# A change to a kernel

A Trainium2 kernel in raw Bass for eight cores. Each change is traced through the code before it is run; then its result is given, and at the end why.

## The inputs

From the reference program:

~~~python
D_MODEL = 2048
BATCH = 8
SEQ = 2048
DEPTH = 1
HEAD_DIM = 128
N_HEADS_SB = 8
N_HEADS_FOX = 8
D_SB = N_HEADS_SB * HEAD_DIM
D_FOX = N_HEADS_FOX * HEAD_DIM
D_FF = -(-8 * D_MODEL // (3 * 256)) * 256
Q_BLOCK = 128
RMS_EPS = 1e-6
SPLIT_SIZES = (D_SB, D_SB, D_SB, D_FOX, D_FOX, D_FOX, N_HEADS_FOX, D_MODEL, D_MODEL)
SPLIT_POINTS = (D_SB, 2 * D_SB, 3 * D_SB,
                3 * D_SB + D_FOX, 3 * D_SB + 2 * D_FOX, 3 * D_SB + 3 * D_FOX,
                3 * D_SB + 3 * D_FOX + N_HEADS_FOX,
                3 * D_SB + 3 * D_FOX + N_HEADS_FOX + D_MODEL)
D_IN = 3 * D_SB + 3 * D_FOX + N_HEADS_FOX + 2 * D_MODEL
kernel_name = "hybrid_stickbreak_forgetting_gated_block"
def setup_inputs(seed: int = 0) -> dict:
    key = jax.random.key(seed)
    ks = jax.random.split(key, 14)
    f32 = jnp.float32
    def dense(k, fan_in, fan_out):
        return jax.random.normal(k, (DEPTH, fan_in, fan_out), f32) * (fan_in ** -0.5)
    def gain(k):
        return 1.0 + 0.02 * jax.random.normal(k, (DEPTH, D_MODEL), f32)
    return {
        "x": jax.random.normal(ks[0], (BATCH, SEQ, D_MODEL), f32),
        "norm_mix_pre": gain(ks[1]),
        "norm_mix_post": gain(ks[2]),
        "w_in": dense(ks[3], D_MODEL, D_IN),
        "b_forget": 3.0 + 0.1 * jax.random.normal(ks[4], (DEPTH, N_HEADS_FOX), f32),
        "w_branch_sb": dense(ks[5], D_SB, D_MODEL),
        "w_branch_fox": dense(ks[6], D_FOX, D_MODEL),
        "w_out": dense(ks[7], D_MODEL, D_MODEL),
        "norm_ffn_pre": gain(ks[8]),
        "norm_ffn_post": gain(ks[9]),
        "w_ffn_gate": dense(ks[10], D_MODEL, D_FF),
        "w_ffn_up": dense(ks[11], D_MODEL, D_FF),
        "w_ffn_down": dense(ks[12], D_FF, D_MODEL),
    }
~~~

## The kernel

This version passes the check below. Parts that the changes do not touch are left out, as marked.

~~~python
import numpy as np
import ml_dtypes
from contextlib import ExitStack
import concourse.bass as bass
import concourse.mybir as mybir
from concourse.bass_utils import run_bass_kernel_spmd
F32 = mybir.dt.float32
BF16 = mybir.dt.bfloat16
AF = mybir.ActivationFunctionType
ALU = mybir.AluOpType
D = 2048
S = 2048
NH = 8
DH = 128
DFF = 5632
DIN = 10248
KC = D // 128
HK = KC // 2
FC = DFF // 128
NB = S // 128
NCH = S // 512
# ... lines 22 to 27 left out
class Res:
    __slots__ = ("name", "w", "rs")
    def __init__(self, name):
        self.name = name
        self.w = None
        self.rs = {}
# ... lines 34 to 38 left out
class Eng:
    def __init__(self, kb, name):
        self.kb = kb
# ... lines 42 to 47 left out
    def wait(self, ev):
        sem, val = ev
        if self.waited.get(sem, 0) >= val:
            return
        self.prog.append(("w", sem, val))
        self.waited[sem] = val
    def tick(self):
        if self.count >= EPOCH:
            self.sem = self.kb.new_sem("e_" + self.name)
            self.own_sems.add(self.sem)
# ... lines 58 to 60 left out
    def replay(self, eng):
        regs = {}
        for it in self.prog:
            if it[0] == "w":
                eng.wait_ge(it[1], it[2])
            else:
                _, calls, sem, inc = it
# ... lines 68 to 78 left out
class KB:
# ... lines 80 to 88 left out
    def new_sem(self, name):
        self.nsem += 1
        return self.stack.enter_context(self.nc.semaphore(f"{name}_{self.nsem}"))
    def dsem(self, name):
        return DSem(self.new_sem("d_" + name))
# ... lines 94 to 114 left out
    def op(self, E, meth, kw, reads=(), writes=()):
        return self.group(E, [(meth, kw)], reads, writes)
    def group(self, E, calls, reads=(), writes=()):
        for ev in self._deps(reads, writes):
            if E is self.pe and ev[0] in E.own_sems:
                continue
            E.wait(ev)
# ... lines 122 to 125 left out
    def dma(self, Q, ds, out, in_, reads=(), writes=()):
        return self.dma_multi(Q, ds, [(out, in_)], reads, writes)
    def dma_t(self, Q, ds, out, in_, reads=(), writes=()):
        for ev in self._deps(reads, writes):
            Q.wait(ev)
        Q.prog.append(("o", [("dma_start_transpose", dict(out=out, in_=in_))], ds.sem, 16))
# ... lines 132 to 135 left out
    def dma_multi(self, Q, ds, pairs, reads=(), writes=()):
        for ev in self._deps(reads, writes):
            Q.wait(ev)
        Q.prog.append(("o", [("dma_start", dict(out=o, in_=i)) for o, i in pairs], ds.sem, 16))
# ... lines 140 to 143 left out
class Alloc:
# ... lines 145 to 152 left out
    def kill(self, res):
        keep = []
        for it in self.live:
            (self.dead if it[2] is res else keep).append(it)
        self.live = keep
# ... lines 158 to 169 left out
class Filler:
    def __init__(self, items, total):
        self.items = list(items)
        self.n = len(self.items)
        self.total = max(1e-9, total)
        self.done = 0.0
    def tick(self, w=1.0):
        self.done += w
        want = self.n * min(1.0, self.done / self.total)
        while self.items and self.n - len(self.items) < want - 1e-9:
            self.items.pop(0)()
    def flush(self):
        while self.items:
            self.items.pop(0)()
class Slot:
    def __init__(self, kb, name, shape, dtype, off, dma=False, parts=0):
        nbytes = int(np.prod(shape[1:])) * (2 if dtype == BF16 else 4)
        assert off % 64 == 0 and off >= Alloc.BASE and off + nbytes <= Alloc.LIMIT, (name, off, nbytes)
        al = kb.al
        al.n += 1
        self.kb = kb
        self.name = name
        self.off = off
        self.end = off + nbytes
        self.t = kb.nc.alloc_sbuf_tensor_at(f"{name}_{al.n}", shape, dtype, offset=off)
        self.rp = [Res(f"{name}_{i}") for i in range(max(1, parts))]
        for r in self.rp:
            al.register(off, self.end, r)
        self.r = self.rp[0]
        self.ds = kb.dsem(name) if dma else None
    def kill(self):
        for r in self.rp:
            self.kb.al.kill(r)
class Seq:
    def __init__(self, off, end):
        self.off = off
        self.end = end
    def take(self, nbytes):
        o = self.off
        self.off = (o + nbytes + 63) // 64 * 64
        assert self.off <= self.end, (self.off, self.end)
        return o
def build_nc(debug=None, upto=99):
    nc = bass.Bass("TRN2", target_bir_lowering=False)
    G = {}
    G["xC"] = nc.dram_tensor("xC", [NCH, 128, KC, 512], F32, kind="ExternalInput").ap()
    G["wqkv_t"] = nc.dram_tensor("wqkv_t", [48, 128, KC, 128], F32, kind="ExternalInput").ap()
    G["wf_t"] = nc.dram_tensor("wf_t", [128, KC, 8], F32, kind="ExternalInput").ap()
    G["wg_t"] = nc.dram_tensor("wg_t", [32, 128, KC, 128], F32, kind="ExternalInput").ap()
    G["wb_t"] = nc.dram_tensor("wb_t", [KC, 128, 2 * NH, 128], F32, kind="ExternalInput").ap()
    G["wo_t"] = nc.dram_tensor("wo_t", [KC, 128, KC, 128], F32, kind="ExternalInput").ap()
    G["wfg_t"] = nc.dram_tensor("wfg_t", [FC, 128, KC, 128], F32, kind="ExternalInput").ap()
    G["wfu_t"] = nc.dram_tensor("wfu_t", [FC, 128, KC, 128], F32, kind="ExternalInput").ap()
    G["wfd_t"] = nc.dram_tensor("wfd_t", [KC, 128, FC, 128], F32, kind="ExternalInput").ap()
    G["gains_d"] = nc.dram_tensor("gains", [128, 4 * KC], F32, kind="ExternalInput").ap()
    G["bf_d"] = nc.dram_tensor("bfg", [128, 128], F32, kind="ExternalInput").ap()
    G["cbf_d"] = nc.dram_tensor("cbf", [128, 7 * 128], BF16, kind="ExternalInput").ap()
    G["cf_d"] = nc.dram_tensor("cf32", [128, 2 * 128], F32, kind="ExternalInput").ap()
    G["outT"] = nc.dram_tensor("outT", [D, S], F32, kind="ExternalOutput").ap()
    G["OTs"] = nc.dram_tensor("OTs", [2 * NH, DH, S], BF16).ap()
    G["sigs"] = nc.dram_tensor("sigs", [2 * KC, 128, S], BF16).ap()
# ... lines 231 to 236 stand in the diff
        kb = KB(nc, top)
        kb.al = Alloc(nc)
        banks = []
        pairs = []
        for i in range(4):
            t = top.enter_context(nc.psum_tensor(f"ps{i}", [128, 1024], F32))
            pairs.append(t)
            banks.append((t[:, 0:512], Res(f"ps{2 * i}")))
            banks.append((t[:, 512:1024], Res(f"ps{2 * i + 1}")))
        G["zview"] = [pairs[1], pairs[2]]
        _emit(nc, kb, banks, G, upto)
        with nc.Block() as block:
            @block.sync
            def _(e):
                kb.sp.replay(e)
            @block.tensor
            def _(e):
                kb.pe.replay(e)
            @block.scalar
            def _(e):
                kb.act.replay(e)
            @block.vector
            def _(e):
                kb.dve.replay(e)
            @block.gpsimd
            def _(e):
                kb.pool.replay(e)
    return nc
def interleave(a, b):
# ... lines 266 to 268 left out
    for i, x in enumerate(a):
        out.append(x)
        want = (i + 1) * m // max(1, n)
        while j < want:
            out.append(b[j])
            j += 1
    out += b[j:]
    return out
def _emit(nc, kb, banks, G, upto):
    PE, ACT, DVE, POOL, SP = kb.pe, kb.act, kb.dve, kb.pool, kb.sp
    al = kb.al
    xC = G["xC"]
    wqkv_t, wf_t, wg_t, wb_t, wo_t = G["wqkv_t"], G["wf_t"], G["wg_t"], G["wb_t"], G["wo_t"]
# ... lines 282 to 287 stand in the diff
    cbf = Slot(kb, "cbf", [128, 7 * 128], BF16, mem.take(1792), dma=True)
    cf = Slot(kb, "cf", [128, 2 * 128], F32, mem.take(1024), dma=True)
    gains = Slot(kb, "gains", [128, 4 * KC], F32, mem.take(256), dma=True)
    bfg = Slot(kb, "bfg", [128, 128], F32, mem.take(512), dma=True)
    o_bias = mem.take(2048)
    o_u = mem.take(65536)
    o_qkv = mem.take(24576)
    o_vt = mem.take(4096)
# ... lines 296 to 301 left out
    o_wt = mem.take(32768)
# ... lines 303 to 305 left out
    kb.dma(SP, cbf.ds, cbf.t[:, :], cbf_d, writes=[cbf.r])
    kb.dma(SP, cf.ds, cf.t[:, :], cf_d, writes=[cf.r])
    kb.dma(SP, gains.ds, gains.t[:, :], gains_d, writes=[gains.r])
    kb.dma(SP, bfg.ds, bfg.t[:, :], bf_d, writes=[bfg.r])
    ones_bf = cbf.t[:, 0:128]
    mincl_bf = cbf.t[:, 512:640]
    tri_f = cf.t[:, 0:128]
    ones_f = cf.t[:, 128:256]
    def rstd_of(bank, dst_ap, dst_r, tmp):
        bt, br = bank
        kb.op(DVE, "tensor_scalar", dict(out=tmp.t[:, 0:512], in0=bt[:, :], scalar1=1.0 / D, scalar2=EPS,
                                         op0=ALU.mult, op1=ALU.add), writes=[br, tmp.r])
        kb.op(ACT, "activation", dict(out=tmp.t[:, 0:512], in_=tmp.t[:, 0:512], func=AF.Ln), writes=[tmp.r])
# ... lines 319 to 325 stand in the diff
    sgst = [Slot(kb, f"sgst{i}", [128, 512], BF16, o_sg + 1024 * i, dma=True) for i in range(3)]
    OT_res = [[Res(f"OT{hh}_{c}") for c in range(NCH)] for hh in range(2 * NH)]
    sig_res = [Res(f"sig{g}") for g in range(2 * KC)]
    qkv = []
    for par in range(2):
        o = o_qkv + 12288 * par
        q_ = Slot(kb, f"qT{par}", [128, S], BF16, o, parts=NCH)
        k_ = Slot(kb, f"kT{par}", [128, S], BF16, o + 4096, parts=NCH)
        v_ = Slot(kb, f"V{par}", [128, NB, 128], BF16, o + 8192, parts=NCH)
        vds = [kb.dsem(f"v{par}_{c}") for c in range(NCH)]
        qkv.append((q_, k_, v_, vds))
    VT = [Slot(kb, f"VT{i}", [128, 512], BF16, o_vt + 1024 * i) for i in range(2)]
    Ost = [Slot(kb, f"Ost{i}", [128, 512], BF16, o_vt + 2048 + 1024 * i, dma=True) for i in range(2)]
    cnt = {"p": 0, "o": 0, "vt": 0, "sg": 0}
    pb = [banks[0], banks[1]]
    def load_tile(n):
        if n >= 6 * NH:
            return
        hh = heads[n // 3]
        br, h = divmod(hh, NH)
        j = (1, 0, 2)[n % 3]
        sl = wring[n % 5]
        kb.dma(POOL, sl.ds, sl.t[:, :, :], wqkv_t[br * 24 + j * 8 + h], writes=[sl.r])
    def proj_parts(i):
        hh = heads[i]
        wk, wq, wv = [wring[(3 * i + j) % 5] for j in range(3)]
        qT, kT, V, vds = qkv[i % 2]
        rev = hh < NH
        def tile_items(wsl, tc, evict):
            st_ = {}
            def part(q):
                if q == 0:
                    st_["b"] = pb[cnt["p"] % 2]
                    cnt["p"] += 1
                bt, br_ = st_["b"]
# ... lines 361 to 367 stand in the diff
        def span(tc):
            return slice(S - 512 * (tc + 1), S - 512 * tc) if rev else slice(512 * tc, 512 * (tc + 1))
        def into(dst, tc, sc, flip):
            def evict(bt, br_):
                o_ = dst.t[:, span(tc)] if flip else dst.t[:, 512 * tc:512 * (tc + 1)]
                if flip and rev:
                    o_ = o_[:, ::-1]
                kb.op(ACT, "activation", dict(out=o_, in_=bt[:, :], func=AF.Copy, scale=sc),
                      writes=[br_, dst.rp[tc]])
            return evict
        def into_v(tc):
            def evict(bt, br_):
# ... lines 380 to 382 left out
                kb.op(ACT, "activation", dict(out=o_, in_=bt[:, :], func=AF.Copy), writes=[br_, vt.r])
                b0 = span(tc).start // 128
                kb.dma_t(SP, vds[tc], V.t[:, b0:b0 + 4, :], vt.t[:, :], reads=[vt.r], writes=[V.rp[tc]])
            return evict
        out = []
        for tc in range(NCH):
# ... lines 389 to 392 left out
    def proj_tiles(i):
        tiles = [t for part in proj_parts(i) for t in part]
        def before(tile, ns):
            f = tile[0]
            tile[0] = lambda: ([load_tile(n) for n in ns], f())
# ... lines 398 to 401 left out
    for g in range(2 * KC):
        c, kind = divmod(g, 2)
        def gate_load(g):
            c_, kind_ = divmod(g, 2)
            sl = gring[g % 2]
            kb.dma(POOL, sl.ds, sl.t[:, :, :], wg_t[kind_ * KC + c_], writes=[sl.r])
        def gate_part(g, tc, q, st_):
            if tc == 0 and q == 0 and g + 1 < 2 * KC:
                gate_load(g + 1)
            sl = gring[g % 2]
            if q == 0:
                st_["b"] = pb[cnt["p"] % 2]
                cnt["p"] += 1
# ... lines 415 to 421 stand in the diff
                kb.op(ACT, "activation", dict(out=so.t[:, :], in_=bt[:, :], func=AF.Sigmoid), writes=[br_, so.r])
                kb.dma(ACT, so.ds, sigs[g, :, tc * 512:(tc + 1) * 512], so.t[:, :], reads=[so.r], writes=[sig_res[g]])
        for tc in range(NCH):
            st_ = {}
            gate_q.append([lambda g=g, tc=tc, q=q, st_=st_: gate_part(g, tc, q, st_) for q in range(4)])
    def gates(n):
        return [gate_q.pop(0) for _ in range(min(n, len(gate_q)))]
    wfb = Slot(kb, "wfb", [128, KC, 8], BF16, o_st, dma=True)
    zf = Slot(kb, "zf", [128, 128], F32, o_st + 256)
# ... lines 431 to 522 stand in the diff
    class Steps:
        def __init__(self):
            self.now = 0.0
            self.later = []
        def after(self, us, f):
            self.later.append((self.now + us, f))
        def step(self, us=1.0):
# ... lines 530 to 534 left out
        def drain(self):
            while self.later:
                self.step()
    steps = Steps()
    SBW = sum(128 * (i + 1) for i in range(NB))
    FXW = NCH * (NCH + 1) // 2 * 4
    SB_US = 113.0
    FX_US = 60.0
    WTA = Slot(kb, "WTA", [128, NB, 512], BF16, o_wt)
# ... lines 544 to 648 left out
    def attn_fox(hh, par, filler):
# ... lines 650 to 654 left out
        def block(c, b, n, ac, bO, rO, st):
# ... lines 656 to 671 left out
            last = (b == n - 1)
# ... lines 673 to 725 left out
    OT = {"sb": [None] * NCH, "fx": [None] * NCH, "ds": [kb.dsem(f"ot{i}") for i in range(NCH)]}
    def get_sb(t, off):
        sl = Slot(kb, f"OTsb{t}", [128, NH, 512], BF16, off, dma=True)
# ... lines 729 to 743 left out
        for sl in kap + bet + Pr + wp + [wfb, zf, tots, pre, cumL]:
# ... lines 745 to 753 left out
    def get_last(t):
        kb.dma(SP, OT["ds"][t], OT["fx"][t].t[:, NH - 1, :], OTs[2 * NH - 1, :, t * 512:(t + 1) * 512],
               reads=[OT_res[2 * NH - 1][t]], writes=[OT["fx"][t].rp[1]])
    sig = []
    wbr = []
    def load_wb(c):
        if c < KC:
            kb.dma(POOL, wbr[c % 3].ds, wbr[c % 3].t[:, :, :], wb_t[c], writes=[wbr[c % 3].r])
    def load_sig(c):
        if c < KC:
            for j in range(2):
                sl = sig[c % 2][j]
                kb.dma(SP, sl.ds, sl.t[:, :], sigs[2 * c + j], reads=[sig_res[2 * c + j]], writes=[sl.r])
    def sig_early():
        for sl in wring:
            sl.kill()
        for i in range(2):
            sig.append([Slot(kb, f"sig{i}_{j}", [128, S], BF16, o_wr + 8192 * i + 4096 * j, dma=True) for j in range(2)])
            load_sig(i)
    def wb_early():
        for sl in qkv[0][0:3]:
            sl.kill()
        for i in range(3):
# ... lines 777 to 783 stand in the diff
        tiles = proj_tiles(i + 1) if i + 1 < nH else []
        if hh < NH:
            filler = Filler(sum(interleave(tiles, gates(gsb[hh])), []), SBW)
            attn_sb(hh, i % 2, filler)
        else:
            if i + 1 == nH:
                steps.after(1.0, sig_early)
                steps.after(15.0, free_sb)
                steps.after(15.0, wb_early)
            filler = Filler(sum(tiles, []), FXW)
            attn_fox(hh, i % 2, filler)
        filler.flush()
    steps.drain()
    assert not gate_q and all(r.w is not None for r in sig_res)
    for t in range(NCH):
        get_last(t)
    for sl in [uT, biasT] + gring + sgst + VT + Ost + pbuf + acc + [hi, lo, rec]:
        sl.kill()
    for sl in qkv[1][0:3]:
        sl.kill()
    TH = 1024
    h_res = [[Res(f"h{c}_{q}") for q in range(NCH)] for c in range(KC)]
    mix_res = [[Res(f"mix{c}_{q}") for q in range(2)] for c in range(KC)]
    ff_res = [[Res(f"ff{c}_{q}") for q in range(2)] for c in range(KC)]
    wdb_res = [Res(f"wdb{c}") for c in range(KC)]
    nofill = Filler([], 1)
    merged = [Slot(kb, f"merged{i}", [128, KC, TH], BF16, o_u + 32768 * (1 - i), parts=2) for i in range(2)]
# ... lines 811 to 819 stand in the diff
        if c == KC - 1:
            load_wo(0)
            load_wo(1)
        wb = wbr[c % 3]
        for t in range(NCH):
            b0, b1 = banks[2 * (bx % 4)], banks[2 * (bx % 4) + 1]
            a1, a2 = m1[bx % 2], m2[bx % 2]
            bx += 1
            tsl = slice(t * 512, (t + 1) * 512)
            hsl = slice((t % 2) * 512, (t % 2 + 1) * 512)
            for (bt, br_), ot, k0 in ((b0, OT["sb"][t], 0), (b1, OT["fx"][t], NH)):
                kb.group(PE, [("matmul", dict(out=bt[:, :], lhsT=wb.t[:, k0 + k, :], rhs=ot.t[:, k, :],
                                              start=(k == 0), stop=(k == NH - 1))) for k in range(NH)],
                         reads=[wb.r] + ot.rp, writes=[br_])
            for a, (bt, br_), sg in ((a1, b0, sig[c % 2][0]), (a2, b1, sig[c % 2][1])):
                kb.op(DVE, "tensor_tensor", dict(out=a.t[:, :], in0=bt[:, :], in1=sg.t[:, tsl], op=ALU.mult),
                      reads=[sg.r], writes=[br_, a.r])
            kb.op(POOL, "tensor_tensor", dict(out=merged[t // 2].t[:, c, hsl], in0=a1.t[:, :], in1=a2.t[:, :], op=ALU.add),
                  reads=[a1.r, a2.r], writes=[merged[t // 2].rp[t % 2]])
        load_sig(c + 2)
    for sl in OT["sb"] + OT["fx"] + sig[0] + sig[1] + m1 + m2 + wbr:
        sl.kill()
    pos = lambda c: 2 * (c % HK) + c // HK
    mixh = [Slot(kb, f"mixh{c}", [128, TH], F32, o_wt + 4096 * pos(c), dma=True, parts=2) for c in range(KC)]
    sW = Seq(o_m, o_fx)
# ... lines 845 to 859 stand in the diff
            lag.pop(0)()
    def square_into(ac, first, src_ap, src_rw, src_ro, keep):
        if first:
            kb.op(ACT, "activation", dict(out=ac.t[:, :], in_=src_ap, func=AF.Square), reads=src_ro,
# ... lines 864 to 878 stand in the diff
                hsl = slice(tc * 512, (tc + 1) * 512)
                kb.group(PE, [("matmul", dict(out=bt[:, :], lhsT=wo.t[:, k, :], rhs=merged[hf].t[:, k, hsl],
                                              start=(k == 0), stop=(k == KC - 1))) for k in range(KC)],
                         reads=[wo.r, merged[hf].rp[tc]], writes=[br_])
                if hf == 0:
# ... lines 884 to 890 stand in the diff
                after_group()
# ... lines 892 to 935 stand in the diff
            kb.op(DVE, "tensor_tensor", dict(out=u2.t[:, d, k, :], in0=u2.t[:, i0, k, :],
                                             in1=u2.t[:, i1, k, :], op=ALU.subtract),
                  reads=[u2p[i0], u2p[i1]], writes=[u2p[d]])
        sub(4, 3, 0)
        sub(5, 2, 4)
        sub(6, 1, 5)
        sub(3, 2, 3)
    def u2_put(n, src_ap, src_r, rs_slot):
        c, tc = order_h[n]
        kh, k = divmod(c, HK)
        pt = part_of[kh][tc]
        kb.op(DVE, "scalar_tensor_tensor", dict(out=u2.t[:, pt, k, :], in0=src_ap,
                                                scalar=gains.t[:, 2 * KC + c:2 * KC + c + 1],
                                                in1=rs_slot.t[:, tc * 512:(tc + 1) * 512], op0=ALU.mult, op1=ALU.mult),
              reads=[src_r, gains.r, rs_slot.rp[tc]], writes=[u2p[pt]])
        if kh == 1 and tc == 1:
            u2_sums(k)
# ... lines 953 to 964 stand in the diff
    comb = [Slot(kb, f"ws{i}", [128, HK, 128], BF16, o_wt + 20480 + 2048 * sord[i]) for i in range(6)]
    rstdm1 = Slot(kb, "rstdm1", [128, TH], F32, o_m, parts=2)
    for i in range(2):
        total(accm[1][i], banks[6 + i])
        rstd_of(banks[6 + i], rstdm1.t[:, i * 512:(i + 1) * 512], rstdm1.rp[i], sqw[0])
    for sl in accm[0] + accm[1] + sqw:
        sl.kill()
    aoff = [o_u + 2048 * i for i in range(16)] + [o_wt + 32768 + 2048 * i for i in range(16)]
    sM = Seq(o_m, o_m_end)
    sM.take(4096)
    rstd3 = Slot(kb, "rstd3", [128, TH], F32, sM.take(4096), parts=2)
    o_c = sM.take(0)
    x1_slots = [Slot(kb, f"x1_{i}", [128, 512], F32, sM.take(2048)) for i in range(2)]
    v_slot = Slot(kb, "vv", [128, 512], F32, sM.take(2048))
    w_slot = Slot(kb, "ww", [128, 512], F32, sM.take(2048))
    sg1 = Slot(kb, "sg1", [128, 512], F32, sM.take(2048))
    aoff += [o_m_end - 2048 * (i + 1) for i in range(12)]
    assert aoff[-1] >= sM.off, (aoff[-1], sM.off)
    aT = [Slot(kb, f"aT{f}", [128, TH], BF16, aoff[f], parts=2) for f in range(FC)]
    fl_off = [o_vt, o_vt + 2048, o_bias]
# ... lines 985 to 994 stand in the diff
        if f < FC:
            sl = rr[raw_n["l"] % 5]
            raw_n["l"] += 1
            raw_slot[(f, j)] = sl
            kb.dma(POOL, sl.ds, sl.t[:, :, :], (wfg_t, wfu_t)[j][f], writes=[sl.r])
    def gateup(hf, filler, early):
        wops = {}
        def comb_w(f):
            g, u = raw_slot[(f, 0)], raw_slot[(f, 1)]
            a11, a12 = g.t[:, 0:HK, :], g.t[:, HK:KC, :]
            a21, a22 = u.t[:, 0:HK, :], u.t[:, HK:KC, :]
            sl = []
            for _ in range(4):
                sl.append(comb[raw_n["s"] % 6])
                raw_n["s"] += 1
            s2, s3, s1, s4 = sl
            def tt(dst, in0, in1, op, rd):
                kb.op(DVE, "tensor_tensor", dict(out=dst.t[:, :, :], in0=in0, in1=in1, op=op), reads=rd, writes=[dst.r])
            tt(s1, a21, a22, ALU.add, [u.r])
# ... lines 1014 to 1018 left out
        def prod(f, p, bank, start, stop):
            wt, wr_, part = wops[f][p]
            bt, br_ = bank
# ... lines 1022 to 1074 left out
    def hp1_items():
# ... lines 1076 to 1082 left out
        def f(n):
            c, tc = n_of[n]
            q = 2 + tc
            hsl = slice(tc * 512, (tc + 1) * 512)
# ... lines 1087 to 1101 left out
        items = [lambda n=n: f(n) for n in range(32)]
# ... lines 1103 to 1108 left out
    def fin0_items():
        n_of = [(c, tc) for c in range(KC) for tc in range(2)]
        def ld(n):
            if n < 32:
                c, tc = n_of[n]
                hsl = slice(tc * 512, (tc + 1) * 512)
                kb.dma(SP, fA.ds, fA.t[:, :], hs[c * 128:(c + 1) * 128, hsl], reads=[h_res[c][tc]], writes=[fA.r])
                kb.dma(SP, fB.ds, fB.t[:, :], ffs[c, :, hsl], reads=[ff_res[c][tc]], writes=[fB.r])
        def f(n):
            c, tc = n_of[n]
            hsl = slice(tc * 512, (tc + 1) * 512)
# ... lines 1120 to 1135 left out
    class Wd:
# ... lines 1137 to 1154 left out
        def kill(self):
            for sl in self.sl:
                sl.kill()
    wd = [None, None, None]
    def early0():
        for sl in (rr[3], rr[4], comb[2], comb[3]):
# ... lines 1161 to 1164 left out
        for sl in (rr[3], rr[4], comb[0], comb[1]):
# ... lines 1166 to 1170 left out
        for sl in rr + comb + x1_slots + [v_slot, w_slot, sg1]:
# ... lines 1172 to 1176 left out
    def down_group(wdc, tc):
        bt, br_ = banks[dcn["b"] % 4]
        dcn["b"] += 1
        hsl = slice(tc * 512, (tc + 1) * 512)
# ... lines 1181 to 1188 left out
    hl = [fA, fB]
# ... lines 1190 to 1192 left out
    wst_ds = [kb.dsem(f"wdst{i}") for i in range(3)]
# ... lines 1194 to 1206 left out
    fill = Filler([lambda n=n: u21(n) for n in range(32)], KC - 1)
    for c in range(KC):
        wdc = wd[c % 3]
        for tc in range(2):
            bt, br_ = down_group(wdc, tc)
# ... lines 1212 to 1224 left out
    while pend:
        stat_mm(*pend.pop(0))
    for i in range(2):
        rstd_of(banks[6 + i], rstd3.t[:, i * 512:(i + 1) * 512], rstd3.rp[i], ffst[0])
    for sl in wd + ffst:
        sl.kill()
    rr = [Slot(kb, f"rawb{i}", [128, KC, 128], BF16, o_wt + 4096 * i, dma=True) for i in range(5)]
    comb = [Slot(kb, f"wsb{i}", [128, HK, 128], BF16, o_wt + 20480 + 2048 * sord[i]) for i in range(6)]
# ... lines 1233 to 1237 left out
    raw_n["l"] = 0
    raw_n["s"] = 4
    for f, j in ((0, 0), (0, 1), (1, 0), (1, 1)):
        load_raw(f, j)
    fill = Filler(fin0_items(), FC - 2)
    gateup(1, fill, early1)
    fill.flush()
# ... lines 1245 to 1252 stand in the diff
            wd[si % 3].load(SP, wdb[si % KC], [wdb_res[si % KC]])
# ... lines 1254 to 1276 stand in the diff
    load_wd1(1)
    load_wd1(2)
    fill = nofill
    for tc in range(2):
# ... lines 1281 to 1287 stand in the diff
                stat_mm(*pend.pop(0))
# ... lines 1289 to 1294 stand in the diff
        fill.flush()
        rstd_of(banks[6 + tc], rstd3.t[:, tc * 512:(tc + 1) * 512], rstd3.rp[tc], fA)
        if tc == 0:
            fill = Filler([lambda n=n: fin1(n) for n in range(KC)], KC - 1)
    for n in range(KC, 2 * KC):
        fin1(n)
    last = {}
    for sem, val in final_events:
        last[sem] = max(last.get(sem, 0), val)
    for sem, val in last.items():
        SP.wait((sem, val))
# ... lines 1306 to 1319 left out
def make_in_maps(inputs, cores):
# ... lines 1321 to 1323 left out
    gains = np.ascontiguousarray(g.reshape(4, KC, 128).transpose(2, 0, 1).reshape(128, 4 * KC))
    bfg = np.ascontiguousarray(np.broadcast_to(
# ... lines 1326 to 1338 left out
        "wo_t": tiles(np.asarray(inputs["w_out"], np.float32)[0]),
# ... lines 1340 to 1357 left out
~~~

## The check

Each version is built for the chip and then run in the instruction-level simulator with its race detector on. The run must end, and the outputs must be finite and agree with the reference within bounds. A version can fail by a data race, a semaphore race, a deadlock, NaN or inf, wrong values, a read of memory that it has not written, or a refusal by the build. The simulator fills memory that was never written with NaN and refuses most reads of bytes that still belong to an earlier tile.

## Change 1, to the kernel above

~~~diff
--- before.py
+++ after.py
@@ -231,6 +231,7 @@
     G["mixs"] = nc.dram_tensor("mixs", [KC, 128, 1024], F32).ap()
     G["hs"] = nc.dram_tensor("hs", [D, S], F32).ap()
     G["ffs"] = nc.dram_tensor("ffs", [KC, 128, 1024], F32).ap()
+    G["wob"] = nc.dram_tensor("wob", [KC, 128, KC, 128], BF16).ap()
     G["wdb"] = nc.dram_tensor("wdb", [KC, 128, FC, 128], BF16).ap()
     with ExitStack() as top:
         arena = top.enter_context(nc.sbuf_tensor("arena", [128, 212736], mybir.dt.uint8))
@@ -282,6 +283,7 @@
     wfg_t, wfu_t, wfd_t = G["wfg_t"], G["wfu_t"], G["wfd_t"]
     gains_d, bf_d, cbf_d, cf_d, outT = G["gains_d"], G["bf_d"], G["cbf_d"], G["cf_d"], G["outT"]
     OTs, sigs, mixs, hs, ffs, wdb = G["OTs"], G["sigs"], G["mixs"], G["hs"], G["ffs"], G["wdb"]
+    wob = G["wob"]
     final_events = []
     zview = G["zview"]
     mem = Seq(Alloc.BASE, Alloc.LIMIT)
@@ -319,7 +321,7 @@
         kb.op(ACT, "activation", dict(out=dst_ap, in_=tmp.t[:, 0:512], func=AF.Exp, scale=-0.5),
               reads=[tmp.r], writes=[dst_r])
     biasT = Slot(kb, "biasT", [128, NCH, NH, NB], F32, o_bias)
-    uT = Slot(kb, "uT", [128, KC, S], BF16, o_u, parts=NCH)
+    uT = Slot(kb, "uT", [128, KC, S], BF16, o_u, parts=2 * NCH)
     heads = [h for i in range(NH) for h in (i, NH + i)]
     wring = [Slot(kb, f"wr{i}", [128, KC, 128], BF16, o_wr + 4096 * i, dma=True) for i in range(5)]
     gring = [Slot(kb, f"wgr{i}", [128, KC, 128], BF16, o_g + 4096 * i, dma=True) for i in range(2)]
@@ -361,7 +363,7 @@
                 kb.group(PE, [("matmul", dict(out=bt[:, :], lhsT=wsl.t[:, k, :],
                                               rhs=uT.t[:, k, tc * 512:(tc + 1) * 512],
                                               start=(k == 0), stop=(k == KC - 1))) for k in range(4 * q, 4 * q + 4)],
-                         reads=[wsl.r, uT.rp[tc]], writes=[br_])
+                         reads=[wsl.r, uT.rp[2 * tc + q // 2]], writes=[br_])
                 if q == 3:
                     evict(bt, br_)
             return [lambda q=q: part(q) for q in range(4)]
@@ -415,7 +417,7 @@
             bt, br_ = st_["b"]
             kb.group(PE, [("matmul", dict(out=bt[:, :], lhsT=sl.t[:, k, :], rhs=uT.t[:, k, tc * 512:(tc + 1) * 512],
                                           start=(k == 0), stop=(k == KC - 1))) for k in range(4 * q, 4 * q + 4)],
-                     reads=[sl.r, uT.rp[tc]], writes=[br_])
+                     reads=[sl.r, uT.rp[2 * tc + q // 2]], writes=[br_])
             if q == 3:
                 so = sgst[cnt["sg"] % 3]
                 cnt["sg"] += 1
@@ -431,92 +433,117 @@
     tots = Slot(kb, "tots", [128, 128], F32, o_st + 768)
     pre = Slot(kb, "pre", [128, 136], F32, o_st + 1280)
     cumL = Slot(kb, "cumL", [128, 128], F32, o_st + 1856)
-    kb.dma(POOL, wfb.ds, wfb.t[:, :, :], wf_t, writes=[wfb.r])
-    for n in range(3):
-        load_tile(n)
     sA = Seq(o_fx, o_st)
     xs = [Slot(kb, f"xs{i}", [128, KC, 512], F32, sA.take(32768), parts=4) for i in range(2)]
     xds = [[kb.dsem(f"xs{i}_{j}") for j in range(4)] for i in range(2)]
     sqs = [Slot(kb, f"sq{i}", [128, 512], BF16, sA.take(1024)) for i in range(4)]
     rstd1 = [Slot(kb, f"rstd1_{i}", [128, 512], F32, sA.take(2048)) for i in range(2)]
     tmp1 = Slot(kb, "tmp1", [128, 512], F32, sA.take(2048))
+    xda = [[kb.dsem(f"xa{i}_{j}") for j in range(4)] for i in range(2)]
     def load_x(t):
         x = xs[t % 2]
         for j in range(4):
-            kb.dma(SP, xds[t % 2][j], x.t[:, 4 * j:4 * j + 4, :], xC[t, :, 4 * j:4 * j + 4, :], writes=[x.rp[j]])
-    def stats_x(t):
+            alt = t < 2 and j % 2 == 1
+            kb.dma(ACT if alt else SP, (xda if alt else xds)[t % 2][j], x.t[:, 4 * j:4 * j + 4, :],
+                   xC[t, :, 4 * j:4 * j + 4, :], writes=[x.rp[j]])
+    def square_x(t, c):
         x = xs[t % 2]
-        for c in range(KC):
-            q = sqs[c % 4]
-            kb.op(ACT, "activation", dict(out=q.t[:, :], in_=x.t[:, c, :], func=AF.Square),
-                  reads=[x.rp[c // 4]], writes=[q.r])
-            bt, br = banks[2 + t % 2]
-            kb.op(PE, "matmul", dict(out=bt[:, :], lhsT=ones_bf, rhs=q.t[:, :], start=(c == 0), stop=(c == KC - 1)),
-                  reads=[q.r, cbf.r], writes=[br])
-        rstd_of(banks[2 + t % 2], rstd1[t % 2].t[:, :], rstd1[t % 2].r, tmp1)
+        q = sqs[c % 4]
+        kb.op(ACT, "activation", dict(out=q.t[:, :], in_=x.t[:, c, :], func=AF.Square),
+              reads=[x.rp[c // 4]], writes=[q.r])
+        bt, br = banks[2 + t % 2]
+        kb.op(PE, "matmul", dict(out=bt[:, :], lhsT=ones_bf, rhs=q.t[:, :], start=(c == 0), stop=(c == KC - 1)),
+              reads=[q.r, cbf.r], writes=[br])
+        if c == KC - 1:
+            rstd_of(banks[2 + t % 2], rstd1[t % 2].t[:, :], rstd1[t % 2].r, tmp1)
+            norm_x(t)
     def norm_x(t):
         x = xs[t % 2]
         for c in range(KC):
             kb.op(DVE, "scalar_tensor_tensor", dict(out=uT.t[:, c, t * 512:(t + 1) * 512], in0=x.t[:, c, :],
                                                     scalar=gains.t[:, c:c + 1], in1=rstd1[t % 2].t[:, :],
                                                     op0=ALU.mult, op1=ALU.mult),
-                  reads=[x.rp[c // 4], gains.r, rstd1[t % 2].r], writes=[uT.rp[t]])
-    bF, rF = banks[4]
+                  reads=[x.rp[c // 4], gains.r, rstd1[t % 2].r], writes=[uT.rp[2 * t + c // HK]])
+        if t + 2 < NCH:
+            load_x(t + 2)
+    bF, rF = banks[7]
     def forget_mm(t):
         for blk in range(4 * t, 4 * t + 4):
             kb.group(PE, [("matmul", dict(out=bF[:, blk * 8:(blk + 1) * 8], lhsT=uT.t[:, k, blk * 128:(blk + 1) * 128],
                                           rhs=wfb.t[:, k, :], start=(k == 0), stop=(k == KC - 1))) for k in range(KC)],
-                     reads=[uT.rp[t], wfb.r], writes=[rF])
+                     reads=uT.rp[2 * t:2 * t + 2] + [wfb.r], writes=[rF])
     p0 = proj_parts(0)
     load_x(0)
     load_x(1)
-    stats_x(0)
-    norm_x(0)
-    load_x(2)
+    POOL.wait(xs[0].rp[1].w)
+    load_tile(0)
+    kb.dma(POOL, wfb.ds, wfb.t[:, :, :], wf_t, writes=[wfb.r])
+    load_tile(1)
+    load_tile(2)
+    for c in range(KC):
+        square_x(0, c)
     for t in range(NCH):
-        if t + 1 < NCH:
-            stats_x(t + 1)
-        for it in sum(p0[t], []):
+        items = sum(p0[t], [])
+        nx = [lambda t=t, c=c: square_x(t + 1, c) for c in range(KC)] if t + 1 < NCH else []
+        for i, it in enumerate(items):
             it()
+            for _ in range(2):
+                if nx:
+                    nx.pop(0)()
         if t == 0:
             load_tile(3)
             load_tile(4)
+        if t == 1:
+            gate_load(0)
         forget_mm(t)
-        if t + 1 < NCH:
-            norm_x(t + 1)
-            if t + 3 < NCH:
-                load_x(t + 3)
     load_tile(5)
     for sl in xs + sqs + rstd1 + [tmp1]:
         sl.kill()
-    def forget_fin():
-        kb.op(DVE, "tensor_tensor", dict(out=zf.t[:, :], in0=bF[:, 0:128], in1=bfg.t[:, :], op=ALU.add),
-              reads=[bfg.r], writes=[rF, zf.r])
-        kb.op(ACT, "activation", dict(out=zf.t[:, :], in_=zf.t[:, :], func=AF.Exp, scale=-1.0), writes=[zf.r])
-        kb.op(DVE, "tensor_scalar_add", dict(out=zf.t[:, :], in0=zf.t[:, :], scalar1=1.0), writes=[zf.r])
-        kb.op(ACT, "activation", dict(out=zf.t[:, :], in_=zf.t[:, :], func=AF.Ln), writes=[zf.r])
-        bW, rW = banks[6]
-        bT, rT = banks[7]
-        kb.op(PE, "matmul", dict(out=bW[:, 0:128], lhsT=tri_f, rhs=zf.t[:, :], start=True, stop=True),
-              reads=[zf.r, cf.r], writes=[rW])
-        kb.op(PE, "matmul", dict(out=bT[:, 0:128], lhsT=ones_f, rhs=zf.t[:, :], start=True, stop=True),
-              reads=[zf.r, cf.r], writes=[rT])
-        kb.op(DVE, "tensor_copy", dict(out=tots.t[:, :], in_=bT[:, 0:128]), writes=[rT, tots.r])
-        kb.op(DVE, "memset", dict(ap=pre.t[:, 0:8], constant=0.0), writes=[pre.r])
-        for blk in range(1, NB + 1):
-            kb.op(DVE, "tensor_tensor", dict(out=pre.t[:, blk * 8:(blk + 1) * 8], in0=pre.t[:, (blk - 1) * 8:blk * 8],
-                                             in1=tots.t[:, (blk - 1) * 8:blk * 8], op=ALU.add),
-                  reads=[tots.r], writes=[pre.r])
-        kb.op(DVE, "tensor_tensor", dict(out=cumL.t[:, :], in0=bW[:, 0:128], in1=pre.t[:, 0:128], op=ALU.add),
-              reads=[pre.r], writes=[rW, cumL.r])
-        for c in range(NCH):
-            for h in range(NH):
+    def forget_steps():
+        bW = bF[:, 128:256]
+        bT = bF[:, 256:384]
+        def f_add():
+            kb.op(DVE, "tensor_tensor", dict(out=zf.t[:, :], in0=bF[:, 0:128], in1=bfg.t[:, :], op=ALU.add),
+                  reads=[bfg.r], writes=[rF, zf.r])
+        def f_exp():
+            kb.op(ACT, "activation", dict(out=zf.t[:, :], in_=zf.t[:, :], func=AF.Exp, scale=-1.0), writes=[zf.r])
+        def f_one():
+            kb.op(DVE, "tensor_scalar_add", dict(out=zf.t[:, :], in0=zf.t[:, :], scalar1=1.0), writes=[zf.r])
+        def f_ln():
+            kb.op(ACT, "activation", dict(out=zf.t[:, :], in_=zf.t[:, :], func=AF.Ln), writes=[zf.r])
+        def f_mm():
+            kb.op(PE, "matmul", dict(out=bW, lhsT=tri_f, rhs=zf.t[:, :], start=True, stop=True),
+                  reads=[zf.r, cf.r], writes=[rF])
+            kb.op(PE, "matmul", dict(out=bT, lhsT=ones_f, rhs=zf.t[:, :], start=True, stop=True),
+                  reads=[zf.r, cf.r], writes=[rF])
+            kb.op(DVE, "tensor_copy", dict(out=tots.t[:, :], in_=bT), writes=[rF, tots.r])
+            kb.op(DVE, "memset", dict(ap=pre.t[:, 0:8], constant=0.0), writes=[pre.r])
+        def f_pre(j):
+            for blk in range(4 * j + 1, 4 * j + 5):
+                kb.op(DVE, "tensor_tensor", dict(out=pre.t[:, blk * 8:(blk + 1) * 8], in0=pre.t[:, (blk - 1) * 8:blk * 8],
+                                                 in1=tots.t[:, (blk - 1) * 8:blk * 8], op=ALU.add),
+                      reads=[tots.r], writes=[pre.r])
+        def f_cum():
+            kb.op(DVE, "tensor_tensor", dict(out=cumL.t[:, :], in0=bW, in1=pre.t[:, 0:128], op=ALU.add),
+                  reads=[pre.r], writes=[rF, cumL.r])
+        def f_bias(c, hs_):
+            for h in hs_:
                 pc = 4 * (c + 1) * 8 + h
                 kb.op(DVE, "tensor_scalar", dict(out=biasT.t[:, c, h, :], in0=cumL.t[:, h:128:8],
                                                  scalar1=pre.t[:, pc:pc + 1], scalar2=None,
                                                  op0=ALU.subtract),
                       reads=[cumL.r, pre.r], writes=[biasT.r])
-    forget_fin()
+        f_add()
+        steps.after(3.0, f_exp)
+        steps.after(6.0, f_one)
+        steps.after(9.0, f_ln)
+        steps.after(14.0, f_mm)
+        for j in range(4):
+            steps.after(20.0 + 3 * j, lambda j=j: f_pre(j))
+        steps.after(33.0, f_cum)
+        for c in range(NCH):
+            for j in range(2):
+                steps.after(36.0 + 3 * (2 * c + j), lambda c=c, j=j: f_bias(c, range(4 * j, 4 * j + 4)))
     def store_O(hh, c, ost):
         kb.dma(SP, ost.ds, OTs[hh, :, c * 512:(c + 1) * 512], ost.t[:, :], reads=[ost.r],
                writes=[OT_res[hh][c]])
@@ -777,7 +804,7 @@
             wbr.append(Slot(kb, f"wbr{i}", [128, 2 * NH, 128], BF16, o_qkv + 4096 * i, dma=True))
         load_wb(0)
         load_wb(1)
-    gate_load(0)
+    forget_steps()
     nH = 2 * NH
     for i in range(nH):
         hh = heads[i]
@@ -811,9 +838,14 @@
     m1 = [Slot(kb, f"m1_{i}", [128, 512], F32, o_wr + 16384 + 2048 * i) for i in range(2)]
     m2 = [Slot(kb, f"m2_{i}", [128, 512], F32, o_g + 2048 * i) for i in range(2)]
     wor = [Slot(kb, f"wor{i}", [128, KC, 128], BF16, o_fx + 4096 * i, dma=True) for i in range(3)]
+    wob_res = [Res(f"wob{c}") for c in range(KC)]
+    wob_ds = [kb.dsem(f"wob{i}") for i in range(3)]
     def load_wo(n):
-        if n < 2 * KC:
-            kb.dma(POOL, wor[n % 3].ds, wor[n % 3].t[:, :, :], wo_t[n % KC], writes=[wor[n % 3].r])
+        if n < KC:
+            kb.dma(POOL, wor[n % 3].ds, wor[n % 3].t[:, :, :], wo_t[n], writes=[wor[n % 3].r])
+        elif n < 2 * KC:
+            kb.dma(POOL, wor[n % 3].ds, wor[n % 3].t[:, :, :], wob[n - KC], reads=[wob_res[n - KC]],
+                   writes=[wor[n % 3].r])
     bx = 0
     for c in range(KC):
         load_wb(c + 2)
@@ -845,15 +877,18 @@
     rstdm0 = Slot(kb, "rstdm0", [128, TH], F32, sW.take(4096), parts=2)
     rstd20 = Slot(kb, "rstd20", [128, TH], F32, sW.take(4096), parts=2)
     accm = [[Slot(kb, f"accm{hf}_{i}", [128, 512], F32, sW.take(2048)) for i in range(2)] for hf in range(2)]
-    acch = [Slot(kb, f"acch{i}", [128, 512], F32, sW.take(2048)) for i in range(2)]
-    sqw = [Slot(kb, f"sqw{i}", [128, 512], F32, sW.take(2048)) for i in range(2)]
-    xh = [Slot(kb, f"xh{i}", [128, 512], F32, sW.take(2048), dma=True) for i in range(3)]
+    sqb = [Slot(kb, f"sqb{i}", [128, 512], BF16, sW.take(1024)) for i in range(3)]
+    sqw = [Slot(kb, f"sqw{i}", [128, 512], F32, sW.take(2048)) for i in range(3)]
+    xh = [Slot(kb, f"xh{i}", [128, 512], F32, o_qkv + 2048 * i, dma=True) for i in range(12)]
+    xh += [Slot(kb, f"xh{12 + i}", [128, 512], F32, sW.take(2048), dma=True) for i in range(2)]
+    NX = len(xh)
     tmpw = Slot(kb, "tmpw", [128, 512], F32, o_bias)
-    mst = [Slot(kb, f"mst{i}", [128, 512], F32, o_vt + 2048 * i, dma=True) for i in range(2)]
+    mst = [Slot(kb, f"mst{i}", [128, 512], F32, o, dma=True) for i, o in
+           enumerate([o_vt, o_vt + 2048, sW.take(2048)])]
     def total(ac, bank):
         kb.op(PE, "matmul", dict(out=bank[0][:, :], lhsT=ones_f, rhs=ac.t[:, :], start=True, stop=True),
               reads=[ac.r, cf.r], writes=[bank[1]])
-    wn = {"b": 0, "s": 0}
+    wn = {"b": 0, "s": 0, "m": 0}
     lag = []
     def settle(keep=0):
         while len(lag) > keep:
@@ -864,15 +899,28 @@
                   writes=src_rw + [ac.r])
             return
         settle(1)
-        q = sqw[wn["s"] % 2]
+        q = sqw[wn["s"] % 3]
         wn["s"] += 1
         kb.op(ACT, "activation", dict(out=q.t[:, :], in_=src_ap, func=AF.Square), reads=src_ro, writes=src_rw + [q.r])
         lag.append(lambda: kb.op(DVE, "tensor_tensor", dict(out=ac.t[:, :], in0=ac.t[:, :], in1=q.t[:, :], op=ALU.add),
                                  reads=[q.r], writes=[ac.r]))
+    order_h = [(c, tc) for k in range(HK) for c in (k, k + HK) for tc in range(2)]
+    def ld_x(n):
+        if n < 32:
+            c, tc = order_h[n]
+            kb.dma(SP, xh[n % NX].ds, xh[n % NX].t[:, :], xC[tc, :, c, :], writes=[xh[n % NX].r])
+    def stat_mm(bi, sq_ap, sq_res, first, last):
+        sb_t, sb_r = banks[bi]
+        kb.op(PE, "matmul", dict(out=sb_t[:, :], lhsT=ones_bf, rhs=sq_ap, start=first, stop=last),
+              reads=[sq_res, cbf.r], writes=[sb_r])
     def wout(hf, after_group):
         for c in range(KC):
             load_wo(hf * KC + c + 2)
             wo = wor[(hf * KC + c) % 3]
+            if hf == 0:
+                kb.dma(SP, wob_ds[c % 3], wob[c], wo.t[:, :, :], reads=[wo.r], writes=[wob_res[c]])
+                if c < NX:
+                    ld_x(c)
             for tc in range(2):
                 bt, br_ = banks[wn["b"] % 4]
                 wn["b"] += 1
@@ -884,7 +932,8 @@
                     m = mixh[c]
                     kb.op(ACT, "activation", dict(out=m.t[:, hsl], in_=bt[:, :], func=AF.Copy), writes=[br_, m.rp[tc]])
                 else:
-                    m = mst[tc]
+                    m = mst[wn["m"] % 3]
+                    wn["m"] += 1
                     kb.op(ACT, "activation", dict(out=m.t[:, :], in_=bt[:, :], func=AF.Copy), writes=[br_, m.r])
                     kb.dma(ACT, m.ds, mixs[c, :, hsl], m.t[:, :], reads=[m.r], writes=[mix_res[c][tc]])
                 square_into(accm[hf][tc], c == 0, bt[:, :], [br_], [], 1)
@@ -892,44 +941,48 @@
         settle()
     wout(0, lambda: None)
     merged[0].kill()
-    u2 = Slot(kb, "u2", [128, 7, HK, 512], BF16, o_u + 32768, parts=7)
-    u2p = u2.rp
-    order_h = [(c, tc) for k in range(HK) for c in (k, k + HK) for tc in range(2)]
+    u2 = None
+    u2p = None
+    pend_h = []
     def m0_fin():
         for i in range(2):
             total(accm[0][i], banks[6 + i])
             rstd_of(banks[6 + i], rstdm0.t[:, i * 512:(i + 1) * 512], rstdm0.rp[i], tmpw)
-        ld_x(0)
-        ld_x(1)
-    def ld_x(n):
-        if n < 32:
-            c, tc = order_h[n]
-            kb.dma(SP, xh[n % 3].ds, xh[n % 3].t[:, :], xC[tc, :, c, :], writes=[xh[n % 3].r])
     def h0(n):
         if n < 32:
             c, tc = order_h[n]
             m = mixh[c]
             hsl = slice(tc * 512, (tc + 1) * 512)
-            ld_x(n + 2)
             kb.op(DVE, "scalar_tensor_tensor", dict(out=m.t[:, hsl], in0=m.t[:, hsl], scalar=gains.t[:, KC + c:KC + c + 1],
                                                     in1=rstdm0.t[:, hsl], op0=ALU.mult, op1=ALU.mult),
                   reads=[gains.r, rstdm0.rp[tc]], writes=[m.rp[tc]])
-            kb.op(POOL, "tensor_tensor", dict(out=m.t[:, hsl], in0=m.t[:, hsl], in1=xh[n % 3].t[:, :], op=ALU.add),
-                  reads=[xh[n % 3].r], writes=[m.rp[tc]])
+            kb.op(POOL, "tensor_tensor", dict(out=m.t[:, hsl], in0=m.t[:, hsl], in1=xh[n % NX].t[:, :], op=ALU.add),
+                  reads=[xh[n % NX].r], writes=[m.rp[tc]])
+        if len(pend_h) > 1 or n >= 32:
+            while len(pend_h) > (0 if n >= 32 else 1):
+                stat_mm(*pend_h.pop(0))
         if n > 0:
-            c, tc = order_h[n - 1]
+            n -= 1
+            c, tc = order_h[n]
             m = mixh[c]
             hsl = slice(tc * 512, (tc + 1) * 512)
-            square_into(acch[tc], n - 1 < 2, m.t[:, hsl], [], [m.rp[tc]], 2)
+            q = sqb[n % 3]
+            kb.op(ACT, "activation", dict(out=q.t[:, :], in_=m.t[:, hsl], func=AF.Square), reads=[m.rp[tc]], writes=[q.r])
+            pend_h.append((6 + tc, q.t[:, :], q.r, n < 2, n >= 30))
             kb.dma(SP, m.ds, hs[c * 128:(c + 1) * 128, hsl], m.t[:, hsl], reads=[m.rp[tc]], writes=[h_res[c][tc]])
             if tc == 1:
                 h_res[c][0].w = h_res[c][1].w
+            ld_x(n + NX)
     def h0_fin():
-        h0(32)
-        settle()
+        nonlocal u2, u2p
+        while pend_h:
+            stat_mm(*pend_h.pop(0))
         for i in range(2):
-            total(acch[i], banks[6 + i])
             rstd_of(banks[6 + i], rstd20.t[:, i * 512:(i + 1) * 512], rstd20.rp[i], tmpw)
+        for sl in xh:
+            sl.kill()
+        u2 = Slot(kb, "u2", [128, 7, HK, 512], BF16, o_u + 32768, parts=7)
+        u2p = u2.rp
     part_of = ((0, 3), (1, 2))
     def u2_sums(k):
         def sub(d, i0, i1):
@@ -953,12 +1006,12 @@
     def u20(n):
         c, tc = order_h[n]
         u2_put(n, mixh[c].t[:, tc * 512:(tc + 1) * 512], mixh[c].rp[tc], rstd20)
-    items = [lambda n=n: h0(n) for n in range(32)] + [h0_fin] + [lambda n=n: u20(n) for n in range(32)]
+    items = [lambda n=n: h0(n) for n in range(33)] + [h0_fin] + [lambda n=n: u20(n) for n in range(32)]
     items = [lambda: None, m0_fin] + items
-    fill = Filler(items, 31)
+    fill = Filler(items, 29)
     wout(1, fill.tick)
     fill.flush()
-    for sl in mixh + [rstdm0, rstd20] + acch + xh + [merged[1], tmpw] + mst + wor:
+    for sl in mixh + [rstdm0, rstd20] + sqb + [merged[1], tmpw] + mst + wor:
         sl.kill()
     rr = [Slot(kb, f"raw{i}", [128, KC, 128], BF16, o_wt + 4096 * i, dma=True) for i in range(5)]
     sord = [4, 5, 0, 1, 2, 3]
@@ -985,10 +1038,6 @@
     fA = Slot(kb, "fA", [128, 512], F32, fl_off[0], dma=True)
     fB = Slot(kb, "fB", [128, 512], F32, fl_off[1], dma=True)
     sqh = [Slot(kb, f"sqh{i}", [128, 512], BF16, fl_off[2] + 1024 * i) for i in range(2)]
-    def stat_mm(bi, sq_ap, sq_res, first, last):
-        sb_t, sb_r = banks[bi]
-        kb.op(PE, "matmul", dict(out=sb_t[:, :], lhsT=ones_bf, rhs=sq_ap, start=first, stop=last),
-              reads=[sq_res, cbf.r], writes=[sb_r])
     raw_n = {"l": 0, "s": 0}
     raw_slot = {}
     def load_raw(f, j):
@@ -1245,8 +1294,9 @@
     gateup_kill()
     u2.kill()
     down_alloc()
-    fft = [Slot(kb, f"fft{i}", [128, 512], F32, u2.off + 2048 * i) for i in range(28)]
-    hl = [Slot(kb, f"hlz{i}", [128, 512], F32, o_wt + 20480 + 2048 * i, dma=True) for i in range(4)]
+    fft = [Slot(kb, f"fft{i}", [128, 512], F32, u2.off + 2048 * i) for i in range(19)]
+    hl = [Slot(kb, f"hlz{i}", [128, 512], F32, o, dma=True) for i, o in
+          enumerate([o_wt + 20480 + 2048 * i for i in range(4)] + [u2.off + 2048 * i for i in range(19, 28)])]
     ods = [[kb.dsem(f"od{j}_{i}") for i in range(4)] for j in range(2)]
     def load_wd1(si):
         if si < 2 * KC:
@@ -1254,23 +1304,20 @@
     def ld_hz(n):
         if n < 32:
             tc, c = divmod(n, KC)
-            sl = hl[n % 4]
+            sl = hl[n % 13]
             kb.dma(POOL, sl.ds, sl.t[:, :], hs[c * 128:(c + 1) * 128, (2 + tc) * 512:(3 + tc) * 512],
                    reads=[h_res[c][2 + tc]], writes=[sl.r])
     def fin1(n):
         tc, c = divmod(n, KC)
-        ft = fft[n % 28]
-        if n == 0:
-            ld_hz(0)
-            ld_hz(1)
-            ld_hz(2)
-        ld_hz(n + 3)
+        ft = fft[n % 19]
         kb.op(DVE, "scalar_tensor_tensor", dict(out=ft.t[:, :], in0=ft.t[:, :],
                                                 scalar=gains.t[:, 3 * KC + c:3 * KC + c + 1],
                                                 in1=rstd3.t[:, tc * 512:(tc + 1) * 512], op0=ALU.mult, op1=ALU.mult),
               reads=[gains.r, rstd3.rp[tc]], writes=[ft.r])
-        kb.op(DVE, "tensor_tensor", dict(out=ft.t[:, :], in0=ft.t[:, :], in1=hl[n % 4].t[:, :], op=ALU.add),
-              reads=[hl[n % 4].r], writes=[ft.r])
+        kb.op(POOL if tc and n % 3 == 2 else DVE, "tensor_tensor",
+              dict(out=ft.t[:, :], in0=ft.t[:, :], in1=hl[n % 13].t[:, :], op=ALU.add),
+              reads=[hl[n % 13].r], writes=[ft.r])
+        ld_hz(n + 13)
         Q_ = SP if tc else POOL
         final_events.append(kb.dma(Q_, ods[tc][n % 4], outT[c * 128:(c + 1) * 128, (2 + tc) * 512:(3 + tc) * 512],
                                    ft.t[:, :], reads=[ft.r]))
@@ -1281,7 +1328,7 @@
         for c in range(KC):
             si = tc * KC + c
             bt, br_ = down_group(wd[si % 3], tc)
-            ft = fft[si % 28]
+            ft = fft[si % 19]
             sf = sqf[si % 2]
             kb.op(ACT, "activation", dict(out=ft.t[:, :], in_=bt[:, :], func=AF.Copy), writes=[br_, ft.r])
             if pend:
@@ -1289,6 +1336,8 @@
             kb.op(ACT, "activation", dict(out=sf.t[:, :], in_=bt[:, :], func=AF.Square), writes=[br_, sf.r])
             pend.append((6 + tc, sf.t[:, :], sf.r, c == 0, c == KC - 1))
             load_wd1(si + 3)
+            if tc == 0 and c < 13:
+                ld_hz(c)
             fill.tick()
         while pend:
             stat_mm(*pend.pop(0))
~~~

### Trace

1. The hunks, in order.
- DRAM `wob` is added, bf16.
- `uT` gets 8 parts, and its readers name `rp[2*tc + q//2]`.
- Prologue: semaphores `xda`, x loads on ACT, `square_x` interleaved with projections, `bF` moves to bank 7, `gate_load(0)` comes earlier.
- `forget_steps` defers the forget chain and puts `bW` and `bT` into bank 7.
- `load_wo` reloads from `wob`, with `wob_ds` and `wob_res`.
- `sW` holds `sqb`×3, `sqw`×3, two `xh` and a third `mst`. Twelve `xh` sit at `o_qkv`.
- `h0` accumulates statistics in banks 6 and 7, `u2` is allocated late, and the Filler total is 29.
- Tail: `fft` 28→19, `hl` 4→13, `ld_hz` moves, some adds go to POOL. `ods` is unchanged.

2. `uT` parts. `norm_x` writes k=0..7 under `rp[2t]` and k=8..15 under `rp[2t+1]`. Part q reads k=4q..4q+3, so q=0,1 need the first and q=2,3 the second. `forget_mm` names both. The indices agree.

3. Prologue. `load_x(0)` and `load_x(1)` put j=1,3 on ACT with `xda`; these are plain fp32 copies. `norm_x(0)` issues `load_x(2)` and `norm_x(1)` issues `load_x(3)`, each after the DVE reads of that slot are recorded. The moved `wfb` load still precedes `forget_mm(0)`. Are all 16 squares of t+1 emitted? With k, q and v tiles of four parts there are 12 items, and eight suffice; lines 389 to 392 are left out. Statistics use banks 2 and 3, projections banks 0 and 1. `POOL.wait(xs[0].rp[1].w)` waits for `xda[0][1]` ≥ 16, which has one incrementer.

4. Bank 7. `f_add` reads columns 0:128 before `f_mm`. The `start=True` matmul into `bT` clears written-bits of the bank but not data, so `bW` survives to `f_cum` at 33. Every access names `rF`. The last `f_bias` falls at 36+3·7 = 57, below `SB_US = 113.0`. Whether `attn_sb` uses bank 7 is in lines left out.

5. `wob`. The store of c reads `wor[c%3]`. `load_wo(c+3)` waits for that read, and store c+3 waits for that load, so `wob_ds[c%3]` has one DMA in flight. `load_wo(16)` at c=14 reads `wob[0]`, written at c=0. `load_wo(31)` reads `wob[15]`, written at the end of `wout(0)`. The SP store does not cast.

6. Space. `xh[0..11]` covers `o_qkv`..+24576, freed when `wbr` and `qkv[1]` were killed. `u2` is 7·8·512·2 = 57344 bytes from `o_u+32768`, ending at `o_u+90112`, which is `o_qkv+24576`. The overlap is real, and `h0_fin` kills `xh` before creating `u2`; `u20` items follow it. The changed part of `sW` grows from 14336 to 3072+6144+4096+2048 = 15360 bytes; its limit is left out.

7. `h0`. `ld_x(0..13)` is issued in `wout(0)`. `h0(1)` loads x14 into slot 0, which `h0(0)` has read. `h0(18)` loads x31 into slot 3. For `sqb`: `h0(3)` pops item 0, and `h0(4)` pops item 1 and then squares item 3 into `sqb[0]`, already consumed. `h0(32)` empties the list and appends item 31, and `h0_fin` pops it. tc = n%2, so `n < 2` starts and `n >= 30` stops each bank. `m0_fin` is item 2, ahead of `h0(0)`, and `wout` uses banks 0 to 3. Each `mst` slot is rewritten only after its own store completes.

8. `fft` ring, emission order. For tc=1, si=19+k reuses slot k at c=3+k. After three ticks want = 3.2, so `fin1(0..3)` are emitted; at c=15 all 16 are out. `ld_hz(n+13)` refills slot n%13 after the add that read it. The POOL add has only SBUF operands. Emission order holds throughout.

9. `ods` semaphores. The ACT copy into `ft` at si=19 must wait for the store that read slot 0. That event is `ods[0][0]` ≥ 16. Stores n=0,4,8,12 all increment `ods[0][0]`. Later waits are ≥32 at si=23, ≥48 at si=27 and ≥64 at si=31. Can only store 0 meet ≥16? That needs store 4 to be issued after store 0 completes.

10. What ordered them before the change. `fin1(1)` issued `ld_hz(4)` on POOL after store 0, and the add of `fin1(4)` waited for that load. The Trainium skill ("DMA: Bandwidth & Descriptors") states that on SWDGE all 16 engines post an increment, and that each lands only after that engine's earlier writes. The full count of `ld_hz(4)` therefore implied that store 0 had landed, and store 4 came after it. The removed block `ld_hz(n + 3)` carried that wait.

11. After the change. `hl[0..12]` are loaded during tc=0, before any store. Store 4 waits only for the DVE add of `fin1(4)`, which waits on `rstd3`, `ft` and an old load. `ld_hz(17)` on POOL waits for the same add. Nothing in this chain includes store 0's completion. `fin1(0..12)` depend on no tc=1 matmul, so DVE can run them back to back and stores 0, 4, 8 and 12 can overlap. The same Trainium skill page warns that with two DMAs in flight on one semaphore, the later one's early engine completions can fill the count. So ≥16 can be met by a mix of store 0 and store 4, and ACT may overwrite `fft[0]` while it is still being read. How `_deps` picks the value is left out; the patch `h_res[c][0].w = h_res[c][1].w` indicates per-DMA values. The suspicion stays open.

12. `ods[1]` has only the final waits for the maximum, which need every increment, so it is unambiguous.

13. Weighing. Steps 2 to 8 close on printed lines, apart from bank 7 and the `sW` limit, which rest on omitted lines. The one fault followed through is the wait on `ods[0][n%4]`, first at si=19, which different stores can satisfy. The overwrite of `fft` is its consequence and ranks second. If the detector treats one queue's DMAs as completing whole and in order, the version would pass. The forecast is a semaphore race, held with moderate confidence.

Verdict before the run: it fails with a semaphore race (chance of passing: 44 in 100).

### Result

The version failed with a semaphore race.

~~~text
SemaphoreRace: Activation (I-26975) waits for semaphore $245 d_od0_0_146 >= 16, which can be met by Pool (I-35004) (incremented it to 16) and also by Pool (I-35054) (incremented it to 64): on hardware the wait may pass after either.
~~~

## Trying a fix

Steps 9 to 11 found it: d_od0_0_146 is ods[0][0], Activation I-26975 is the ACT copy at si=19, Pool I-35004 is store 0 and Pool I-35054 is store 12. The repair makes POOL wait for store n-4 before store n, and ods[0][1] to ods[0][3] are covered too.

~~~diff
--- before.py
+++ after.py
@@ -1320,4 +1320,6 @@
         ld_hz(n + 13)
         Q_ = SP if tc else POOL
+        if 4 <= n < KC:
+            POOL.wait(final_events[-4])
         final_events.append(kb.dma(Q_, ods[tc][n % 4], outT[c * 128:(c + 1) * 128, (2 + tc) * 512:(3 + tc) * 512],
                                    ft.t[:, :], reads=[ft.r]))
~~~

Each later increment of one ods[0] semaphore now follows the full count of the store before it, so 16, 32, 48 and 64 each name one store. final_events[-4] is store n-4, since fin1 runs in order. No semaphore or space is added, and the waited store needs nothing later from POOL, so no deadlock should arise. The remaining risk is a second fault that the first one hid. Chance of passing: 87 in 100.

The patched version passed the check.

The pass confirms that the race on `ods[0][0]` is gone and no further fault showed in the check; the patched version was not run on a chip. The patch cures the fault: all twelve added waits are needed while four semaphores serve sixteen stores. It gives up part of the overlap: at most four tc=0 output stores are in flight, and POOL holds its later work, the next `ld_hz` included, at each wait.

## Why change 1 failed

Rule, from the Trainium skill ("DMA: Bandwidth & Descriptors") and the message: when DMAs in flight share a semaphore, a later one's engine increments can fill an earlier one's count. Before the change the load-and-add chain behind `ld_hz(n + 3)` likely kept these stores apart.

By that page a chip is exposed too: ACT could overwrite `fft[0]` while store 0 still reads it (not run).

The trace in hindsight. Steps 9 to 11 decided it, and steps 10 and 11 hold. The last sentence of step 9 is too strict: an increment that the wait did not count is also safe when it is ordered after the wait itself. Here stores 4, 8 and 12 are ordered neither after store 0's completion nor after ACT's wait, so the conclusion stands. Step 13 is slightly off: it names only bank 7 and the `sW` limit as resting on omitted lines, but step 3's item count rests on them too. Step 11 argued from store 4, while the message names store 12, which the step also listed as overlapping.

The result settles two doubts. The wait value is per DMA, and the detector does not treat one queue's DMAs as completing in order. Steps 3 (12 items), 4 (bank 7 in `attn_sb`) and 6 (`sW` limit) rested on left-out lines; the patched version keeps that code, so the check accepts it. Step 10's account of the old protection remains an inference.

To carry over. When a prefetch is deepened or a buffer ring resized, list every DMA semaphore shared by several transfers that has a wait below its final count, and check that each later transfer's increments are still ordered after the increments which that wait counts, or after the wait itself.
